# A change to a kernel

A Trainium2 kernel in raw Bass. Each change is traced through the code before it is run; then its result is given, and at the end why.

## The inputs

From the reference program:

~~~python
D_MODEL = 1024
BATCH = 1
SEQ = 2048
DEPTH = 1
DEC_BATCH = 8
DEC_SEQ = 1
PAST_LEN = 4096
PAGE_SIZE = 128
N_META = 16
D_MIX = D_MODEL
D_ATT = D_MIX // 2
D_RNN = D_MIX - D_ATT
HEAD_DIM = 64
N_ATT_HEADS = D_ATT // HEAD_DIM
N_RNN_BLOCKS = 8
RNN_BLOCK = D_RNN // N_RNN_BLOCKS
RNN_CONV = 4
RG_C = 8.0
D_FF = 11 * D_MODEL // 4
FFN_CONV = 3
Q_BLOCK = 128
EPS = 1e-6
ATT_SCALE = HEAD_DIM ** -0.5
FORGET_BIAS_LO = 2.0
FORGET_BIAS_HI = 6.0
D_IN = 3 * D_ATT + N_ATT_HEADS + 2 * D_RNN
SPLIT_IDX = (D_ATT, 2 * D_ATT, 3 * D_ATT, 3 * D_ATT + N_ATT_HEADS, 3 * D_ATT + N_ATT_HEADS + D_RNN)
kernel_name = 'fox_rglru_hymba_decode_step'
~~~

The reference program's inputs, by name, type and shape:

~~~text
x_prompt: float32 [1, 2048, 1024]
x_sample: float32 [8, 1, 1024]
cache_k: float32 [1, 320, 128, 8, 64]
cache_v: float32 [1, 320, 128, 8, 64]
cache_logf: float32 [1, 320, 128, 8]
state_rnn_h: float32 [1, 8, 512]
state_rnn_conv: float32 [1, 8, 3, 512]
state_ffn_conv: float32 [1, 8, 2, 2816]
page_table: int32 [8, 32]
meta_tokens: float32 [16, 1024]
norm_mix: float32 [1, 1024]
w_in: float32 [1, 1024, 2568]
b_forget: float32 [1, 8]
rnn_conv_w: float32 [1, 4, 512]
rnn_conv_b: float32 [1, 512]
w_rg_a: float32 [1, 8, 64, 64]
b_rg_a: float32 [1, 512]
w_rg_x: float32 [1, 8, 64, 64]
b_rg_x: float32 [1, 512]
rg_lambda: float32 [1, 512]
norm_att_out: float32 [1, 512]
norm_rnn_out: float32 [1, 512]
w_out: float32 [1, 1024, 1024]
norm_ffn: float32 [1, 1024]
w_ffn_up: float32 [1, 1024, 5632]
ffn_conv_w: float32 [1, 3, 2816]
ffn_conv_b: float32 [1, 2816]
w_ffn_down: float32 [1, 2816, 1024]
norm_final: float32 [1024]
~~~

## The kernel

This version passes the check below. Parts that the changes do not touch are left out, as marked.

~~~python
from contextlib import ExitStack
import numpy as np
import concourse.bass as bass
from concourse import mybir
F32 = mybir.dt.float32
F32R = mybir.dt.float32r
BF16 = mybir.dt.bfloat16
I32 = mybir.dt.int32
ALU = mybir.AluOpType
ACT = mybir.ActivationFunctionType
AX = mybir.AxisListType
P = 128
DM = 1024
KC = DM // P
DATT = 512
DRNN = 512
NH = 8
HD = 64
# ... lines 19 to 21 left out
NGR = 7
RING = 16
NRS = 3
# ... lines 25 to 31 stand in the diff
NS = 8
TP = 2080
NB = 5
BW = TP // NB
NT = 17
# ... lines 37 to 40 left out
PAGES = 32
DEN_W = 43
NPG = NS * PAGES
NIN = 21
EPS = 1e-6
C_K = DATT
C_V = 2 * DATT
C_F = 3 * DATT
C_XR = C_F + NH
C_GR = C_XR + DRNN
BIG = -1e30
def inner_landed(f):
    return 16 * (f // NGR) + 16 + (32 * 4 * NS + 16 if f % NGR >= 3 else 0)
class Steps:
    def __init__(self, eng, sem):
        self.eng, self.sem, self.base, self.k = eng, sem, 0, 0
    def inc(self, ins):
        ins.then_inc(self.sem, 1)
        self.k += 1
    def settle(self):
        self.eng.wait_ge(self.sem, self.base + self.k)
# ... lines 62 to 80 left out
        end = min((j + 1) * BW, TPR)
# ... lines 82 to 97 left out
def attention_plan(first, last):
    plan = [[] for _ in TILES]
    for n, at in ((0, (0, 2, 3)), (1, (45, 47, 48))):
        if n == 0 and not first or n == 1 and last:
# ... lines 102 to 105 left out
    if not first:
        for t, step in ((1, "evict last"), (2, "row out"), (6, "invert"), (8, "turned"), (12, "spread"), (16, "times"),
                        (18, "store")):
            plan[t].append((step, 0))
    if last:
# ... lines 111 to 158 left out
def build(nc, a, out):
    ctx = ExitStack()
    with ctx:
        def sb(name, shape, dt, stack=ctx):
            return stack.enter_context(nc.sbuf_tensor(name, shape, dt))
# ... lines 164 to 169 left out
        qT = dram("qT", (DATT, TP))
        kT = dram("kT", (DATT, TP))
# ... lines 172 to 177 left out
        qrow = dram("qrow", (NS, DATT))
# ... lines 179 to 183 left out
        onesF = sb("onesF", [P, P], F32)
# ... lines 185 to 188 left out
        rstate = sb("rstate", [P, 4, 3, NS], F32)
# ... lines 190 to 222 left out
        m2 = ExitStack()
        QA = sb("QA", [P, 2, TP], F32R, m2)
        QB = sb("QB", [P, 2, TP], F32R, m2)
        KA = sb("KA", [P, 2, TP], F32R, m2)
        KB = sb("KB", [P, 2, TP], F32R, m2)
        VA = sb("VA", [P, 2, NT, HD + 1], F32, m2)
        PT = sb("PT", [P, 3, BW], F32, m2)
        AO = sb("AO", [P, 2, TP], F32, m2)
        RD = sb("RD", [HD, 2, DEN_W], F32, m2)
        MP = sb("MP", [P, NT, NB], F32, m2)
        MX = sb("MX", [P, NT], F32, m2)
        NM = sb("NM", [P, NT, 66], F32, m2)
        Kpg = sb("Kpg", [P, 4, 2, DATT], F32, m2)
# ... lines 236 to 245 stand in the diff
        dsum = sb("dsum", [P, 2, NH], F32, m2)
        dwide = sb("dwide", [P, 2, P], F32, m2)
        headmask = sb("headmask", [P, DATT], F32, m2)
        od = sb("od", [P, DATT], F32, m2)
# ... lines 250 to 265 stand in the diff
        m2.close()
        m3 = ExitStack()
# ... lines 268 to 277 left out
        fstate = sb("fstate", [P, FC, 2, NS], F32, m3)
# ... lines 279 to 312 left out
        over = sb("over", [P, 6 * KC * P + 4 * P + FC * 4 + FC * 2 * NS + TP + TP + 2 + TP + 2 + 4 * BW + 2 * P - 6 * BW - 2 * FH * P
# ... lines 314 to 319 left out
        PS = ctx.enter_context(nc.psum_tensor("PS", [P, 8, 512], F32))
# ... lines 321 to 362 left out
        go = sem("go")
        phase_end = sem("phase_end")
        c_att = sem("c_att")
        c_att2 = sem("c_att2")
# ... lines 367 to 371 left out
        cb_ok = sem("cb_ok")
# ... lines 373 to 377 left out
        nm = sem("nm")
# ... lines 379 to 390 left out
        nw_ld = sem("nw_ld")
        kp = sem("kp")
        kpp = sem("kpp")
        kd = sem("kd")
        kf = sem("kf")
        mr = sem("mr")
        de = sem("de")
        dn = sem("dn")
        vd = sem("vd")
        df = sem("df")
# ... lines 401 to 403 left out
        kq = sem("kq")
# ... lines 405 to 416 left out
        mix_at = [32 * 4 * NS + 16] * 8 + [24 * NH + 16, 24 * NH + 32]
# ... lines 418 to 452 left out
        def _(e):
            for s in (*x_st, *t_st, *z_st, r_st, r_gate, r_act, r_y, t_pe, t_ev, pv, kf, df, vd, mr, *ao_st, od_s,
# ... lines 455 to 469 left out
            e.dma_start(xin[NMETA:NMETA + NS, 0], a["x_sample"][:, 0, :]).then_inc(x_last, 16)
# ... lines 471 to 484 left out
            def fetch_values(h, v):
# ... lines 486 to 488 left out
                e.dma_start(vnew[:, v], out["v_sample"][0][bass.ds(h, 1), 0].rearrange("o h d -> o (h d)"))\
                    .then_inc(va_ld[v], 16)
# ... lines 491 to 498 stand in the diff
                    at = pgid[0:1, bass.ds(s * PAGES + 2 * g, 8)]
                    _, held[name] = nc.values_load_multi_w_load_instructions(at, engines=(mybir.EngineType.SP,), min_val=0,
                                                                             max_val=npool - 1)
                return held[name][2 * (g % 4):2 * (g % 4) + 2]
            def fetch_pages(name, dst, done, s, g):
                for m, page in enumerate(page_ids(name, s, g)):
                    e.dma_start(dst[:, g % 4, m], a[name][0][bass.ds(page, 1)].rearrange("o p h d -> (o p) (h d)"))\
                        .then_inc(done[g % 4], 16)
            def fetch_keys(s, g):
                e.wait_ge(kpp, 16 * s + g - 3)
                e.sem_inc(go, 1)
                fetch_pages("cache_k", Kpg, kg_ld, s, g)
            def fetch_cached_values(s, g):
                e.wait_ge(vd, 16 * s + g + 1)
                e.sem_inc(go, 1)
                fetch_pages("cache_v", Vpg, vg_ld, s, g)
            def sync_head(i, u, order, more):
                for what, n in order:
# ... lines 517 to 520 left out
                    if what == "values" and more:
                        e.wait_ge(pv, 51 * i + 1)
                        e.sem_inc(go, 1)
                        fetch_values(i + 1, 1 - u)
                    if what == "head" and more > 1:
                        e.wait_ge(prep, 7 * i + 14)
                        e.sem_inc(go, 1)
                        e.wait_ge(dec, i + 3)
                        e.sem_inc(go, 1)
                        fetch_head(i + 2)
                    if what == "query" and more > 1:
                        e.wait_ge(kf, 4 * i + 5)
                        e.sem_inc(go, 1)
# ... lines 534 to 543 left out
            e.wait_ge(c_att2, 1)
# ... lines 545 to 549 left out
            e.dma_start(cnew[:].rearrange("p s h -> p (s h)"),
                        out["logf_sample"][0, :, 0].rearrange("s h -> (s h)").partition_broadcast(P)).then_inc(lf_ld, 16)
# ... lines 552 to 566 left out
            for g in range(8, PAGES // 2):
# ... lines 568 to 570 left out
            e.wait_ge(cb_ok, 1)
# ... lines 572 to 680 left out
            for j in range(NB):
# ... lines 682 to 696 left out
                if j == 0:
# ... lines 698 to 705 left out
                    e.dma_start(gfin[:], a["norm_final"][0].partition_broadcast(P)).then_inc(nf_ld, 16)
# ... lines 707 to 716 left out
        def _(e):
# ... lines 718 to 720 left out
            pool.settle()
            pool.inc(e.affine_select(out=identF[:], in_=identF[:], compare_op=ALU.not_equal, fill=1.0, base=0,
                                     pattern=[[-1, P]], channel_multiplier=1))
            for m in (identB, maskQ, maskK, onesF, triu, rh0, attS):
                pool.inc(e.memset(m[:], 1.0 if m in (onesF, triu) else 0.0))
            pool.settle()
            pool.inc(e.affine_select(out=identB[:], in_=identB[:], compare_op=ALU.not_equal, fill=1.0, base=0,
                                     pattern=[[-1, P]], channel_multiplier=1))
            pool.inc(e.affine_select(out=maskQ[:], in_=maskQ[:], compare_op=ALU.is_ge, fill=BIG, base=0,
                                     pattern=[[-1, P]], channel_multiplier=1))
            pool.inc(e.affine_select(out=maskK[:], in_=maskK[:], compare_op=ALU.is_ge, fill=BIG, base=0,
# ... lines 732 to 734 left out
            def split_w(n, use, u):
# ... lines 736 to 738 left out
                e.sem_inc(go, 1)
                e.tensor_copy(WH[:, u], WR[:, u]).then_inc(w_hi, 1)
                e.wait_ge(w_hi, n + 1)
                e.tensor_tensor(WL[:, u], WR[:, u], WH[:, u].bitcast(F32), ALU.subtract).then_inc(w_lo, 1)
# ... lines 743 to 759 left out
            e.memset(rden[HD:HD + 4], 1.0).then_inc(c_att2, 1)
            e.wait_ge(g_mm, 5 * NIN)
            e.memset(QA[HD:HD + 4, 0].bitcast(F32), 1.0).then_inc(c_att2, 1)
            e.wait_ge(c_att2, 2)
            e.memset(QA[HD:HD + 2, 0].bitcast(F32), 0.0).then_inc(prep, 1)
            e.memset(QA[HD:HD + 4, 1].bitcast(F32), 1.0).then_inc(c_att2, 1)
            e.wait_ge(c_att2, 3)
            def prepare(i, v, first=0, last=7):
# ... lines 768 to 770 left out
                for n in range(first, last):
                    e.wait_ge(prep, own + n)
                    e.sem_inc(go, 1)
# ... lines 774 to 783 left out
                    elif n == 5:
                        e.tensor_tensor(QB[0:HD, v], Qst[0:HD], QB[0:HD, v].bitcast(F32), ALU.subtract).then_inc(prep, 1)
                    else:
                        e.tensor_tensor(KB[HD:P, v], Kst2[HD:P], KB[HD:P, v].bitcast(F32), ALU.subtract)\
                            .then_inc(prep, 1)
            def pool_products(s, v, first, last):
                for g in range(first, last):
                    done = 16 * s + g
                    e.wait_ge(kg_ld[g % 4], 32 * (4 * s + g // 4) + 32)
                    e.wait_ge(nw_ld, 32 * s + 32)
                    if done > 3:
                        e.wait_ge(kd, done - 3)
                    if g == 0 and s:
                        e.wait_ge(kf, 4 * s - 2)
                    if done:
                        e.wait_ge(kpp, done)
                    e.sem_inc(go, 1)
# ... lines 801 to 807 stand in the diff
                e.indirect_dma_start(out=lpage[:, g], out_offset=None,
                                     in_=a["cache_logf"][0].rearrange("n p h -> n (p h)"),
# ... lines 810 to 817 left out
            e.wait_ge(kpp, 8)
            prepare(1, 1, 0, 3)
# ... lines 820 to 836 stand in the diff
            pool_products(1, 1, 0, 16)
            pool_products(2, 0, 0, 4)
# ... lines 839 to 855 left out
            e.wait_ge(kpp, 16 * NS)
# ... lines 857 to 859 left out
            def gain_v(m, u):
# ... lines 861 to 863 left out
                e.sem_inc(go, 1)
                gain = gains[:, 0:KC] if isinstance(m, int) and m < 8 else gains[:, KC:2 * KC]
                e.tensor_tensor(VR[:, u], VR[:, u], gain.unsqueeze(2).to_broadcast([P, KC, P]), ALU.mult)                    .then_inc(v_gn, 1)
            def halve_v(m, u):
# ... lines 868 to 872 left out
                e.sem_inc(go, 1)
                e.tensor_copy(VH[:, u], VR[:, u]).then_inc(v_hi, 1)
                e.wait_ge(v_hi, m + 1)
                e.tensor_tensor(VL[:, u], VR[:, u], VH[:, u].bitcast(F32), ALU.subtract).then_inc(v_lo, 1)
# ... lines 877 to 879 left out
            def norm_low(n):
                c = cols(n, HB)
                e.wait_ge(nhi, n + 1)
                e.tensor_tensor(ML[:, 0:4, c], MF[:, 0:4, c], MH[:, 0:4, c].bitcast(F32), ALU.subtract)\
                    .then_inc(nlo, 1)
            def x2_low(n):
                c = cols(n - 10, HB)
                e.wait_ge(nhi, n + 1)
                e.tensor_tensor(ML[:, :, c], NR[:, n % NRS], MH[:, :, c].bitcast(F32), ALU.subtract).then_inc(nlo, 1)
            def square(k, j, s, first):
# ... lines 890 to 892 left out
                else:
# ... lines 894 to 896 left out
                    e.tensor_tensor(R2[:, cols(j)], R2[:, cols(j)], sqt[:], ALU.add).then_inc(x2_acc, 1)
            pool.inc(e.memset(pick[:], 0.0))
            pool.settle()
# ... lines 900 to 931 left out
            def low_down(n, h):
                e.wait_ge(d_hi, n + 1)
                e.tensor_tensor(DL[h][:], DR[:, h], DH[h][:].bitcast(F32), ALU.subtract).then_inc(d_lo, 1)
# ... lines 935 to 943 left out
        def _(e):
# ... lines 945 to 959 left out
            def empty(t, rows=P):
# ... lines 961 to 965 left out
                e.activation(XH[:, :, t * P:t * P + rows], nrm[:, :, 0:rows], ACT.Copy).then_inc(x_ev, 1)
                e.activation(xst[:, u, :, 0:rows], raw[:, :, 0:rows], ACT.Copy).then_inc(x_ev, 1)
# ... lines 968 to 981 left out
            e.dma_start(rh0[:, :, 0:NS], a["rnn_h"]).then_inc(c_ld, 16)
# ... lines 983 to 985 left out
            def take_tail(ev, slot, stored):
                e.wait_ge(t_pe, ev + 2)
                e.wait_ge(t_st[slot], stored + 1)
                e.activation(TS[0:TAIL, slot, 0], PS[0:TAIL, 5, 0:P], ACT.Copy).then_inc(t_ev, 1)
                e.wait_ge(t_ev, ev + 2)
            lp = out["logf_prompt"][0, 0]
            def store_pair(c, forget=False):
                for j in range(NB):
                    store_block(2 * c + 1, j, xrT[bass.ds(c * P, P), :], z_st)
                    if forget and j == 0:
                        e.wait_ge(l_ax, 1)
                        e.activation(FE[:], FE[:], ACT.Exp, scale=-1.0).then_inc(l_ex, 1)
                    if forget and j == 2:
# ... lines 999 to 1001 left out
                        e.dma_start(out["logf_sample"][0, :, 0, :], FL[NMETA:NMETA + NS, 16]).then_inc(f_st, 16)
# ... lines 1003 to 1005 left out
                e.dma_start(out["rnn_conv_sample"][0][:, 2, bass.ds(c * P, P)],
                            TS[NMETA:NMETA + NS, 0, 0]).then_inc(t_st[0], 16)
                if forget:
# ... lines 1009 to 1011 left out
                    e.activation(sp[:, :, 2], sp[:, :, 1], ACT.Exp, scale=-1.0).then_inc(l_ex, 1)
# ... lines 1013 to 1023 left out
            def take_rows(ev, slot, stored, j, kv, c):
# ... lines 1025 to 1027 left out
                e.activation(TS[0:TAIL, slot, 3], PS[0:TAIL, 5, 3 * P:4 * P], ACT.Copy).then_inc(t_ev, 1)
# ... lines 1029 to 1035 left out
                if j == NB - 1:
                    e.dma_start(one_k[kv][:, f], TS[NMETA:NMETA + NS, slot, 3]).then_inc(t_st[slot], 16)
            def take_states(ev, slot, stored, c):
                e.wait_ge(t_pe, ev + 2)
                e.wait_ge(t_st[slot], stored + 1)
                e.activation(TS[0:TP - TPR + 1, slot, 0], PS[0:TP - TPR + 1, 5, 0:P], ACT.Copy).then_inc(t_ev, 1)
# ... lines 1042 to 1044 left out
                e.dma_start(out["rnn_h_sample"][0][:, f], TS[1:1 + NS, slot, 0]).then_inc(t_st[slot], 16)
            for i in range(2):
# ... lines 1047 to 1052 left out
                for u in range(2):
# ... lines 1054 to 1070 left out
                    e.dma_start(qrow[:, bass.ds(c * P, P)], TS[NMETA:NMETA + NS, slot, 0]).then_inc(t_st[slot], 16)
                    for j in range(NB):
# ... lines 1073 to 1076 left out
                        e.sem_inc(go, 1)
# ... lines 1078 to 1084 left out
                        e.sem_inc(go, 1)
                        e.activation(RW[:, cols(j)], RT[:, 1], ACT.Tanh, bias=sp[:, bass.ds(c, 1), 0],
                                     scale=sp[:, bass.ds(c, 1), 0]).then_inc(r_act, 1)
                        e.activation(RA[:, cols(j)], RT[:, 1], ACT.Exp, bias=sp[:, bass.ds(c, 1), 6],
# ... lines 1089 to 1094 left out
                    for j in range(NB):
# ... lines 1096 to 1099 left out
                        if j == 3:
                            e.wait_ge(r_y, c + 2)
                            e.dma_start(mixT[bass.ds(DATT + c * P, P), :], RX[:, 3:3 + TP]).then_inc(r_st, 16)
# ... lines 1103 to 1105 left out
            e.activation(KA[0:HD, 0], Kst2[0:HD], ACT.Copy).then_inc(prep, 1)
# ... lines 1107 to 1116 left out
            for g in range(2):
                for b in range(2):
                    e.wait_ge(lf_tp, 4 * g + b + 1)
# ... lines 1120 to 1134 stand in the diff
                e.activation(QA[HD:HD + 2, v, 512 * g:512 * g + w], PS[HD:HD + 2, 3 - g % 2, 0:w], ACT.Copy)\
                    .then_inc(na, 1)
            for g in range(NB):
                maxima_row(0, 0, g)
            def evict(i, u, j):
# ... lines 1140 to 1143 left out
                e.activation(AO[0:HD + 1, u, j * BW:j * BW + w], PS[0:HD + 1, 4 + (u + j) % 2, 0:w], ACT.Copy)\
# ... lines 1145 to 1157 left out
            def spread(i, blocks):
                e.wait_ge(rd_ld, 48 * i + 32)
                w = min(blocks * BW, TPR)
                e.dma_start(rden[0:HD, 0:w], rdenT[bass.ds(i, 1), 0:w].rearrange("o n -> (o n)").partition_broadcast(HD))\
# ... lines 1162 to 1170 left out
            def act_head(i, u, plan):
                for t, (j, kt, q0, n, kr) in enumerate(TILES):
# ... lines 1173 to 1175 left out
                    e.activation(PT[0:kr, t % 3, 0:n], PS[0:kr, (u + t) % 2, 0:n], ACT.Exp, scale=0.125).then_inc(ex, 1)
                    for what, n in plan[t - 1] if t else ():
# ... lines 1178 to 1184 left out
                        if what == "evict last":
# ... lines 1186 to 1198 left out
            act_head(7, 1, PLANS[2])
            store_last()
            e.wait_ge(ao_st[0], 16 * 4 + 1)
# ... lines 1202 to 1208 stand in the diff
                e.wait_ge(mix_ld[n], mix_at[n])
                if n == 9:
                    e.wait_ge(na_s, 1)
# ... lines 1212 to 1217 left out
            def norm_high(n):
                c = cols(n, HB)
                e.wait_ge(nst, n + 1)
                e.activation(MH[:, :, c], MF[:, :, c], ACT.Copy).then_inc(nhi, 1)
# ... lines 1222 to 1225 left out
            def x2_high(n):
                e.wait_ge(nr_ld[n % NRS], rows_landed(n))
                e.wait_ge(u_mm, 35 + (n - 10) // 2 + 1)
                e.activation(MH[:, :, cols(n - 10, HB)], NR[:, n % NRS], ACT.Copy).then_inc(nhi, 1)
# ... lines 1230 to 1261 left out
            def act_up(i, u):
# ... lines 1263 to 1266 left out
                for j in range(NB):
# ... lines 1268 to 1270 left out
                    if j == 1:
                        e.wait_ge(tt_pe, f + 2)
                        e.wait_ge(tt_st[u], 32 * i + 1)
                        e.activation(TT[:, u], PS[0:TAIL, 7, 0:P], ACT.Copy).then_inc(tt_ev, 1)
# ... lines 1275 to 1277 left out
                        e.dma_start(out["ffn_conv_sample"][0][:, 1, bass.ds(f * P, P)], TT[NMETA:NMETA + NS, u])\
# ... lines 1279 to 1288 left out
            def split_down(n, h):
# ... lines 1290 to 1292 left out
                e.activation(DH[h][:], DR[:, h], ACT.Copy).then_inc(d_hi, 1)
            def inner_high(j, q):
# ... lines 1295 to 1298 left out
                e.activation(GH[:, f % RING], GR[f % NGR], ACT.Copy).then_inc(gg_hi, 1)
            def take_sum(n, oc, v):
                e.wait_ge(y_tp, n + 2)
                e.sem_inc(go, 1)
# ... lines 1303 to 1305 left out
                one = bass.ds(oc, 1)
                e.wait_ge(y_tk, n + 1)
                e.sem_inc(go, 1)
                for m in range(3):
                    e.activation(ysq[:, m], src[:, m], ACT.Square, accum_out=yq[:, m, one])
                e.activation(ysq[0:TAIL, 3], src[0:TAIL, 3], ACT.Square, accum_out=yq[0:TAIL, 3, one]).then_inc(y_tk, 1)
# ... lines 1312 to 1316 left out
            def final_store(j):
                yp = out["y_prompt"][0]
                for m, (o, w) in enumerate(rows_of):
# ... lines 1320 to 1324 left out
                    if hi < w:
                        e.dma_start(out["y_sample"][:, 0, :], YT[hi:hi + NS, m]).then_inc(y_st, 16)
# ... lines 1327 to 1367 left out
        def _(e):
# ... lines 1369 to 1378 left out
            def low(t, rows=P):
# ... lines 1380 to 1383 left out
                e.tensor_tensor(XL[:, :, c], nrm[:, :, 0:rows], XH[:, :, c].bitcast(F32),
                                ALU.subtract).then_inc(x_lo, 1)
# ... lines 1386 to 1427 left out
            def decay_sums():
# ... lines 1429 to 1440 left out
                e.scalar_tensor_tensor(out=lo.bitcast(F32R), in0=FE[:], scalar=-8.0, in1=hi, op0=ALU.mult,
                                       op1=ALU.subtract).then_inc(f_dv, 1)
# ... lines 1443 to 1492 left out
            for i in range(2):
                for u in range(2):
# ... lines 1495 to 1497 left out
                    one = bass.ds(c, 1)
# ... lines 1499 to 1502 left out
                    for j in range(NB):
# ... lines 1504 to 1509 left out
                        if j == 0:
                            e.wait_ge(r_ld, 16 * c + 16)
                            e.wait_ge(r_act, 22 * c + 1)
                            g_steps.inc(e.tensor_scalar(r[:], x[:, 0:TP], tap(0), tap(4), ALU.mult, ALU.add))
                            g_steps.settle()
                        elif j < 4:
                            g_steps.inc(e.scalar_tensor_tensor(out=r[:], in0=x[:, j:j + TP], scalar=tap(j), in1=r[:],
                                                               op0=ALU.mult, op1=ALU.add))
                            g_steps.settle()
                        else:
                            g_steps.inc(e.tensor_scalar(r[:, smp], rstate[:, one, 0, :].rearrange("p o s -> p (o s)"),
                                                        tap(0), tap(4), ALU.mult, ALU.add))
                            g_steps.settle()
                            for k in (1, 2):
                                g_steps.inc(e.scalar_tensor_tensor(
                                    out=r[:, smp], in0=rstate[:, one, k, :].rearrange("p o s -> p (o s)"),
                                    scalar=tap(k), in1=r[:, smp], op0=ALU.mult, op1=ALU.add))
                                g_steps.settle()
                            e.scalar_tensor_tensor(out=r[:, smp], in0=x[:, 3 + TPR:3 + TPR + NS], scalar=tap(3),
                                                   in1=r[:, smp], op0=ALU.mult, op1=ALU.add).then_inc(r_conv, 1)
                    def times_one_plus_a(j):
# ... lines 1531 to 1533 left out
                        g_steps.inc(e.scalar_tensor_tensor(out=xj, in0=al[:, cols(j)], scalar=1.0, in1=xj,
                                                           op0=ALU.add, op1=ALU.mult))
                    for j in range(NB):
# ... lines 1537 to 1542 left out
                        e.scalar_tensor_tensor(out=x[:, 3 + j * BW:3 + (j + 1) * BW], in0=RT[:, 0], scalar=1.0,
                                               in1=r[:, cols(j)], op0=ALU.add, op1=ALU.mult).then_inc(r_u, 1)
                        if j:
                            times_one_plus_a(j - 1)
                    for j in range(NB):
# ... lines 1548 to 1550 left out
                        if j == 0:
                            times_one_plus_a(NB - 1)
                            e.wait_ge(r_act, 22 * c + 22)
                            g_steps.settle()
                            g_steps.inc(e.tensor_tensor(x[:, 3:3 + TP], x[:, 3:3 + TP], w[:], ALU.mult))
                            g_steps.settle()
                        elif j == 1:
                            e.tensor_tensor_scan(w[:, 0:TPR], al[:, 0:TPR], x[:, 3:3 + TPR], 0.0, ALU.mult, ALU.add)
                            e.tensor_tensor(w[:, TPR:TP], al[:, TPR:TP], rh0[:, one, :].rearrange("p o s -> p (o s)"),
                                            ALU.mult).then_inc(r_h, 1)
                            e.wait_ge(r_h, c + 1)
                            e.tensor_tensor(w[:, TPR:TP], w[:, TPR:TP], x[:, 3 + TPR:3 + TP], ALU.add)\
# ... lines 1563 to 1576 left out
            g_steps.inc(e.memset(NM[:], 0.0))
            e.memset(VA[:, 0, :, HD:HD + 1], 1.0).then_inc(c_att, 1)
            g_steps.settle()
            def piece_max(i, p, banks):
                qt, pc, k0, n, rows, _ = PIECES[p]
                e.wait_ge(mm_mx, 45 * i + p + 1)
                e.tensor_reduce(MP[0:rows, qt, pc:pc + 1], PS[0:rows, banks[p % len(banks)], 0:n], AX.X, ALU.max).then_inc(mx, 1)
# ... lines 1584 to 1597 stand in the diff
                if p in EARLY:
                    if p == EARLY[0]:
                        e.wait_ge(phase_end, 4)
                    page_scores(0, 0, EARLY.index(p))
            g_steps.inc(e.memset(segm, 1.0))
            g_steps.settle()
            g_steps.inc(e.memset(segm.rearrange("p (s g) -> p s g", g=PAGES)[:, :, 0], 0.0))
            g_steps.settle()
            e.sem_inc(on, 5)
            e.wait_ge(lf_ev, 8)
            incl = AO[:, 1, 0:NPG * NH]
# ... lines 1609 to 1659 stand in the diff
                    e.reciprocal(RD[0:rows, 1, 0:w], RD[0:rows, 0, 0:w]).then_inc(rd, 1)
                def times(i, u, w):
                    e.wait_ge(rd_ld, 48 * i + 48)
# ... lines 1663 to 1693 left out
                            times(*((i, u, (NB - 1) * BW) if n else (i - 1, 1 - u, TPR)))
            def sample_invert(s):
                e.wait_ge(df, s + 2)
# ... lines 1697 to 1703 stand in the diff
                e.scalar_tensor_tensor(out=od[:], in0=PS[:, 7, :], scalar=dinv[:, 0:1], in1=headmask[:],
                                       op0=ALU.mult, op1=ALU.mult).then_inc(od_s, 1)
            def sample_keep(s):
                e.wait_ge(av, s + 1)
                e.tensor_copy(attS[:, :, bass.ds(s, 1)], PS[:, 7, 0:4].unsqueeze(2)).then_inc(at_s, 1)
# ... lines 1709 to 1718 left out
            e.wait_ge(rd, 2 * NH + 2)
            e.wait_ge(pv, 51 * NH + 2)
            e.tensor_tensor(AO[0:HD, 1, at], AO[0:HD, 1, at], PS[0:HD, 6, 0:LASTP], ALU.mult).then_inc(on, 1)
            e.wait_ge(at_s, NS + 1)
# ... lines 1723 to 1729 stand in the diff
            def norm_invert(n):
                e.wait_ge(nrs, n + 1)
                e.reciprocal(NG[:, n % 2], NG[:, n % 2]).then_inc(nrc, 1)
            def norm_apply(n):
# ... lines 1734 to 1736 left out
                e.tensor_tensor(x, x, gain.unsqueeze(2).to_broadcast([P, 2, KC // 2, HB]), ALU.mult).then_inc(nst, 1)
            def norm_low(n):
                c = cols(n, HB)
                e.wait_ge(nhi, n + 1)
                e.tensor_tensor(ML[:, 4:8, c], MF[:, 4:8, c], MH[:, 4:8, c].bitcast(F32), ALU.subtract)\
                    .then_inc(nlo_dve, 1)
            def add_first_residual(k):
# ... lines 1744 to 1746 left out
                e.tensor_tensor(XS[:, s], XS[:, s], PS[:, s, 0:BW], ALU.add).then_inc(u_ev, 1)
            def add_residual(m, j):
                e.wait_ge(u_mm, 5 * m + j + 1)
                e.wait_ge(xs_ld[j], 16 * m + 16)
                e.tensor_tensor(XS[:, j], XS[:, j], PS[:, j, 0:BW], ALU.add).then_inc(u_ev, 1)
            def x2_low(n):
                c = cols(n - 10, HB)
                e.wait_ge(nhi, n + 1)
                e.tensor_tensor(ML[:, :, c], NR[:, n % NRS], MH[:, :, c].bitcast(F32), ALU.subtract).then_inc(nst, 1)
# ... lines 1756 to 1788 left out
            g_steps.settle()
            with e.Fori(0, FC // 2) as i:
                g_steps.start(i, 2 * (2 * NB + 3 + NB))
                for u in range(2):
                    f = 2 * i + u
                    one = bass.ds(f, 1)
                    def tap(k):
                        return ftab[:, one, k]
                    def state(k):
                        return fstate[:, one, k, :].rearrange("p o s -> p (o s)")
                    def convolve(j):
# ... lines 1800 to 1805 left out
                        g_steps.inc(e.tensor_scalar(d, x[:, o:o + BW], tap(0), tap(3), ALU.mult, ALU.add))
                        g_steps.settle()
                        g_steps.inc(e.scalar_tensor_tensor(out=d, in0=x[:, o + 1:o + 1 + BW], scalar=tap(1), in1=d,
                                                           op0=ALU.mult, op1=ALU.add))
                        g_steps.settle()
                        ins = e.scalar_tensor_tensor(out=d, in0=x[:, o + 2:o + 2 + BW], scalar=tap(2), in1=d,
                                                     op0=ALU.mult, op1=ALU.add)
                        if j == NB - 1:
# ... lines 1814 to 1821 left out
                            ins = e.scalar_tensor_tensor(out=d, in0=x[:, 2 + TPR:2 + TPR + NS], scalar=tap(2), in1=d,
                                                         op0=ALU.mult, op1=ALU.add)
                        ins.then_inc(gcv, 1)
# ... lines 1825 to 1855 left out
            def add_x2(n, v):
                e.wait_ge(dk, 22 * n + 22)
                e.wait_ge(yx_ld[v], yx0 + 8 * (n - v) + 16)
                e.tensor_tensor(YX[:, v], YX[:, v], PS[:, v, 0:BW], ALU.add).then_inc(y_ev, 1)
            def final_apply(j):
                e.wait_ge(y_tk, 8 * j + 9)
                e.tensor_reduce(yr[:], yq[:], AX.X, ALU.add).then_inc(y_rc, 1)
# ... lines 1863 to 1892 left out
        def _(e):
# ... lines 1894 to 1932 left out
            def forget_step(j):
# ... lines 1934 to 1940 left out
                if j == 2:
# ... lines 1942 to 1945 left out
                    e.matmul(PS[:, 7, 0:NT * NH], onesF[:], flat, start=True, stop=True).then_inc(f_tp, 1)
# ... lines 1947 to 1971 left out
            for i in range(2):
                for u in range(2):
# ... lines 1974 to 2005 left out
                    e.sem_inc(go, 1)
# ... lines 2007 to 2011 left out
            def max_piece(i, v, p, banks):
# ... lines 2013 to 2025 left out
                    d = min(P, n)
                    mm = e.matmul(o[:, n - d:n], identB[0:rows, 0:rows], maskQ[0:rows, 0:d], start=False, stop=True)
# ... lines 2028 to 2034 stand in the diff
                for t in range(4 * g, min(4 * g + 4, NT)):
                    w = min(P, TP - t * P)
                    mm = e.transpose(PS[0:HD + 2, 3 - g % 2, (t % 4) * P:(t % 4) * P + w], NM[0:w, t, :],
# ... lines 2038 to 2047 left out
            def cached_sums(g):
                e.wait_ge(lf_ev, 4 * g + 2)
                for b in range(2):
                    e.matmul(PS[:, 4 + 2 * b, :], triu[:], xtp[:, 512 * b:512 * b + 512], start=True, stop=True)
                    e.matmul(PS[:, 5 + 2 * b, :], onesF[:], xtp[:, 512 * b:512 * b + 512], start=True, stop=True)\
# ... lines 2053 to 2066 left out
            def turn_max(s, v, bank):
                e.wait_ge(kf, 4 * s + 4)
                if bank == 6:
                    e.wait_ge(mx, 45 * s + 45)
# ... lines 2071 to 2077 stand in the diff
                def scores(t):
                    j, kt, q0, n, kr = TILES[t]
                    if t == 0:
# ... lines 2081 to 2092 left out
                def values(t):
# ... lines 2094 to 2097 left out
                            e.wait_ge(va_ld[u], 24 * (i - u) + 48)
                    e.wait_ge(ex, 51 * i + t + 5)
                    o = q0 - j * BW
                    e.matmul(PS[0:HD + 1, 4 + (u + j) % 2, o:o + n], VA[0:kr, u, kt], PT[0:kr, t % 3, 0:n], start=(kt == 0),
                             stop=t in ENDS).then_inc(pv, 1)
                def weight_sum():
                    e.wait_ge(dn, 2 * i + 2)
                    e.wait_ge(at_s, i + 1)
                    e.sem_inc(go, 1)
                    e.matmul(PS[:, 7, 0:1], dwide[:, u], onesF[:, 0:1], start=True, stop=True).then_inc(df, 1)
                def pages(g):
# ... lines 2109 to 2126 stand in the diff
                scores(0)
                for t in range(len(TILES)):
# ... lines 2129 to 2131 left out
                    for what, n in plan[t]:
                        if what == "columns":
                            sample_columns(i - 1 + n)
                        if what == "piece":
                            if n == 2 and plan is not PLANS[0]:
                                e.wait_ge(kf, 4 * i + 5)
# ... lines 2138 to 2148 left out
            def sample_columns(s):
                e.wait_ge(od_s, 2 * s + 3)
                for c in range(4):
                    mm = e.matmul(PS[:, 7, c:c + 1], od[:, c * P:(c + 1) * P], onesF[:, 0:1], start=True, stop=True)
# ... lines 2153 to 2159 left out
            e.matmul(PS[0:HD, 6, 0:LASTP], onesF[HD:HD + 1, 0:HD], AO[HD:HD + 1, 0, 0:LASTP], start=True, stop=True)\
                .then_inc(pv, 1)
            e.wait_ge(pv, 51 * NH + 2)
            e.wait_ge(df, NS + 1)
            e.wait_ge(av, NS)
            e.sem_inc(phase_end, 1)
            e.wait_ge(phase_end, 8)
            def norm_total(n):
# ... lines 2168 to 2170 left out
                for q in range(KC // 2):
                    for g in range(4):
                        o = n * HB + (g % 2) * QW
                        mm = e.matmul(PS[32 * g:32 * g + 32, 5, 0:QW], onesF[:, 0:32],
# ... lines 2175 to 2183 left out
            def x2_total(j):
                e.wait_ge(x2_acc, NT + 35 + j + 1)
                e.wait_ge(nrs, max(10 + j - 1, 10))
                e.matmul(PS[:, 5 + j % 2, 0:BW], onesF[:], R2[:, cols(j)], start=True, stop=True).then_inc(nmm, 1)
# ... lines 2188 to 2235 left out
            def values_chunk(f, u):
                e.wait_ge(v_lo, 2 * f + 10)
                for j in range(NB):
                    dense(9 + 2 * f, 1, j)
                    if j == 0:
                        e.wait_ge(u_ev, 5 * (8 + 2 * f) + 10)
                        e.wait_ge(tt_ev, f + 1)
                        e.sem_inc(go, 1)
# ... lines 2244 to 2257 left out
            def turn_sum(n, v):
# ... lines 2259 to 2261 left out
                e.sem_inc(go, 1)
# ... lines 2263 to 2346 left out
~~~

## The check

Each version is built for the chip and then run in the instruction-level simulator with its race detector on. The run must end, and the outputs must be finite and agree with the reference within bounds. A version can fail by a data race, a semaphore race, a deadlock, NaN or inf, wrong values, a read of memory that it has not written, or a refusal by the build. The simulator fills memory that was never written with NaN and refuses most reads of bytes that still belong to an earlier tile.

## Change 1, to the kernel above

~~~diff
--- before.py
+++ after.py
@@ -25,7 +25,7 @@
 NMETA = 16
 NXI = 4
 NREAL = 2072
-KEEP = 368
+KEEP = 304
 NHN = 3
 SEQ = 2048
 TPR = NMETA + SEQ
@@ -236,10 +236,8 @@
         Vpg = sb("Vpg", [P, 4, 2, DATT], F32, m2)
         prod = sb("prod", [P, 4, 2, DATT], F32, m2)
         cnew = sb("cnew", [P, NS, NH], F32, m2)
-        vnew = sb("vnew", [1, 2, DATT], F32, m2)
-        scw = sb("scw", [P, 2, PAGES + 3, NH], F32, m2)
-        sc = scw[:, :, 0:PAGES, :]
-        sn = sb("sn", [P, 2, NH], F32, m2)
+        scw = sb("scw", [P, 2, 1 + PAGES + 3, NH], F32, m2)
+        sc = scw[:, :, 0:1 + PAGES, :]
         mloc = sb("mloc", [P, 2, NH], F32, m2)
         mtop = sb("mtop", [NH, 1], F32, m2)
         mdiag = sb("mdiag", [NH, NH], F32, m2)
@@ -250,16 +248,17 @@
         dinv = sb("dinv", [P, 1], F32, m2)
         pgid = sb("pgid", [1, NPG], I32, m2)
         pgcol = sb("pgcol", [P, 2], I32, m2)
-        qb = sb("qb", [P, 2, DATT], F32, m2)
+        cb = sb("cb", [P, NS, 1 + PAGES, NH], F32, m2)
         gap = sb("gap", [P, KEEP], F32, m2)
         rden = sb("rden", [P, TP], F32, m2)
         Kst2 = sb("Kst2", [P, TP], F32, m2)
-        cb = sb("cb", [P, NPG, NH], F32, m2)
-        gap2 = sb("gap2", [P, TP - NPG * NH], F32, m2)
+        qb = sb("qb", [P, 2, DATT], F32, m2)
+        knb = sb("knb", [1, 2, DATT], F32, m2)
+        gap2 = sb("gap2", [P, TP - 4 * DATT], F32, m2)
         Qst = sb("Qst", [P, TP], F32, m2)
-        knb = sb("knb", [P, 2, DATT], F32, m2)
+        vnew = sb("vnew", [1, 2, DATT], F32, m2)
         ctot = Vpg[:, 2:4].rearrange("p a b n -> p (a b n)")
-        cwith = cb[:].rearrange("p s h -> p h s")
+        cwith = cb[:, :, 1:1 + PAGES, :].rearrange("p s g h -> p h s g")
         lpage = AO[:, 1, 0:NPG * NH].rearrange("p (g n) -> p g n", g=2)
         segm = Vpg[:, 0:2].rearrange("p a b n -> p (a b n)")
         xtp = VA[:, 1].rearrange("p t d -> p (t d)")
@@ -491,8 +490,7 @@
             def fetch_query(s, v):
                 one = bass.ds(s, 1)
                 e.dma_start(qb[:, v], qrow[one, :].rearrange("o n -> (o n)").partition_broadcast(P)).then_inc(nw_ld, 16)
-                e.dma_start(knb[:, v], out["k_sample"][0][one, 0].rearrange("o h d -> (o h d)").partition_broadcast(P))\
-                    .then_inc(nw_ld, 16)
+                e.dma_start(knb[:, v], out["k_sample"][0][one, 0].rearrange("o h d -> o (h d)")).then_inc(nw_ld, 16)
             held = {}
             def page_ids(name, s, g):
                 if g % 4 == 0:
@@ -801,7 +799,8 @@
                     e.tensor_tensor(prod[:, g % 4], Kpg[:, g % 4], qb[:, v].unsqueeze(1).to_broadcast([P, 2, DATT]),
                                     ALU.mult).then_inc(kpp, 1)
             e.wait_ge(phase_end, 4)
-            e.memset(scw[:, :, PAGES:PAGES + 3, :], 0.0).then_inc(c_att2, 1)
+            e.memset(scw[:, :, 1 + PAGES:1 + PAGES + 3, :], 0.0).then_inc(c_att2, 1)
+            e.memset(scw[:, :, 0, :], 0.0).then_inc(c_att2, 1)
             e.memset(headmask[:], 1.0).then_inc(c_att2, 1)
             e.wait_ge(pg_ld, 32)
             for g in range(2):
@@ -820,17 +819,17 @@
             e.wait_ge(prep, 10)
             pool_products(0, 0, 8, 16)
             e.wait_ge(kpp, 16)
-            e.wait_ge(c_att2, 5)
+            e.wait_ge(c_att2, 6)
             for q in range(4):
                 rows = headmask[q * 32:q * 32 + 32]
                 e.affine_select(out=rows, in_=rows, compare_op=ALU.is_ge, fill=0.0, base=0,
                                 pattern=[[1, DATT]], channel_multiplier=-HD).then_inc(c_att2, 1)
-            e.wait_ge(c_att2, 9)
+            e.wait_ge(c_att2, 10)
             for q in range(4):
                 rows = headmask[q * 32:q * 32 + 32]
                 e.affine_select(out=rows, in_=rows, compare_op=ALU.is_ge, fill=0.0, base=HD - 1,
                                 pattern=[[-1, DATT]], channel_multiplier=HD).then_inc(c_att2, 1)
-            e.wait_ge(c_att2, 13)
+            e.wait_ge(c_att2, 14)
             e.wait_ge(cb_ok, 1)
             prepare(1, 1, 3, 7)
             e.wait_ge(prep, 14)
@@ -1120,15 +1119,14 @@
                     e.activation(xtp[:, 512 * b:512 * b + 512], PS[:, b, :], ACT.Copy).then_inc(lf_ev, 1)
                 for b in range(2):
                     e.wait_ge(lf_tp, 4 * g + b + 3)
-                    for m, view in ((0, cwith), (1, ctot.rearrange("p (h s) -> p h s", h=NH))):
-                        ins = e.activation(view[:, 4 * b:4 * b + 4, P * g:P * g + P],
-                                           PS[:, 4 + 2 * b + m, :].rearrange("p (h s) -> p h s", h=4), ACT.Copy)
+                    for m, view in ((0, cwith), (1, ctot.rearrange("p (h s g) -> p h s g", h=NH, g=PAGES))):
+                        ins = e.activation(view[:, 4 * b:4 * b + 4, 4 * g:4 * g + 4],
+                                           PS[:, 4 + 2 * b + m, :].rearrange("p (h s g) -> p h s g", h=4, g=PAGES), ACT.Copy)
                     ins.then_inc(lf_ev, 1)
             def sample_exp(s, v):
                 e.wait_ge(kf, 4 * s + 5)
                 e.sem_inc(go, 1)
                 e.activation(sc[:, v], sc[:, v], ACT.Exp).then_inc(de, 1)
-                e.activation(sn[:, v], sn[:, v], ACT.Exp).then_inc(de, 1)
             def maxima_row(i, v, g):
                 w = min(512, TP - 512 * g)
                 e.wait_ge(nt, 5 * i + g + 1)
@@ -1202,7 +1200,7 @@
             e.wait_ge(ao_st[1], 16 * 5 + 1)
             e.wait_ge(na, 5 * NH)
             e.wait_ge(ex, 51 * NH + 4)
-            e.wait_ge(de, 2 * NS)
+            e.wait_ge(de, NS)
             e.sem_inc(phase_end, 1)
             e.wait_ge(phase_end, 8)
             def norm_square(n):
@@ -1584,14 +1582,11 @@
                 if p == len(PIECES) - 1:
                     e.wait_ge(mx, 45 * i + 45)
                     e.tensor_reduce(MX[:], MP[:], AX.X, ALU.max).then_inc(nm, 1)
-                    e.wait_ge(nm, 3 * i + 1)
+                    e.wait_ge(nm, 2 * i + 1)
                     e.tensor_scalar(NM[:, :, HD].bitcast(F32R), MX[:], -1.0, None, ALU.mult).then_inc(nm, 1)
-                    e.wait_ge(nm, 3 * i + 2)
-                    e.scalar_tensor_tensor(out=NM[:, :, HD + 1].bitcast(F32R), in0=MX[:], scalar=-1.0, in1=NM[:, :, HD],
-                                           op0=ALU.mult, op1=ALU.subtract).then_inc(nm, 1)
             def page_scores(s, v, g):
                 e.wait_ge(kpp, 16 * s + g + 1)
-                e.tensor_reduce(sc[:, v, 2 * g:2 * g + 2, :], prod[:, g % 4].rearrange("p b (h d) -> p b h d", d=HD), AX.X,
+                e.tensor_reduce(sc[:, v, 1 + 2 * g:3 + 2 * g, :], prod[:, g % 4].rearrange("p b (h d) -> p b h d", d=HD), AX.X,
                                 ALU.add).then_inc(kd, 1)
             for p in range(len(PIECES)):
                 piece_max(0, p, (2, 3))
@@ -1609,51 +1604,48 @@
             g_steps.inc(e.tensor_tensor_scan(incl, segm, ctot, 0.0, ALU.mult, ALU.add))
             g_steps.settle()
             e.wait_ge(lf_ld, 16)
-            last = incl.rearrange("p (h s g) -> p s h g", h=NH, g=PAGES)[:, :, :, PAGES - 1]
-            g_steps.inc(e.tensor_tensor(cnew[:], cnew[:], last, ALU.add))
+            last = incl[0:1].rearrange("p (h s g) -> p s h g", h=NH, g=PAGES)[:, :, :, PAGES - 1]
+            g_steps.inc(e.memset(cb[:, :, 0, :], -BIG))
+            g_steps.settle()
+            g_steps.inc(e.tensor_tensor(cb[0:1, :, 0, :], cnew[0:1], last, ALU.add))
             g_steps.settle()
             g_steps.inc(e.tensor_tensor(incl, incl, ctot, ALU.subtract))
             g_steps.settle()
-            e.tensor_tensor(cb[:].rearrange("p s h -> p h s"), incl.rearrange("p (h s) -> p h s", h=NH),
-                            cwith, ALU.add).then_inc(cb_ok, 1)
+            for h in range(NH):
+                ins = e.tensor_tensor(cwith[:, h], incl.rearrange("p (h s g) -> p h s g", h=NH, g=PAGES)[:, h], cwith[:, h],
+                                      ALU.add)
+            ins.then_inc(cb_ok, 1)
             e.memset(VA[:, 1, :, HD:HD + 1], 1.0).then_inc(c_att, 1)
             e.wait_ge(cb_ok, 1)
             def scores_end(s, v):
                 e.wait_ge(kd, 16 * s + 16)
-                p = prod[:, 0, 0]
-                e.tensor_tensor(p, knb[:, v], qb[:, v], ALU.mult).then_inc(kp, 1)
+                if s == 0:
+                    e.wait_ge(c_att2, 6)
+                p = prod[0:1, 0, 0]
+                e.tensor_tensor(p, knb[:, v], qb[0:1, v], ALU.mult).then_inc(kp, 1)
                 e.wait_ge(kp, s + 1)
-                e.tensor_reduce(sn[:, v], p.rearrange("p (h d) -> p h d", d=HD), AX.X, ALU.add).then_inc(kf, 1)
-                e.scalar_tensor_tensor(out=sc[:, v], in0=sc[:, v], scalar=0.125, in1=cb[:, bass.ds(s * PAGES, PAGES), :],
-                                       op0=ALU.mult, op1=ALU.subtract).then_inc(kf, 1)
+                e.tensor_reduce(scw[0:1, v, 0, :], p.rearrange("p (h d) -> p h d", d=HD), AX.X, ALU.add).then_inc(kf, 1)
+                e.wait_ge(kf, 4 * s + 2)
+                e.scalar_tensor_tensor(out=sc[:, v], in0=sc[:, v], scalar=0.125, in1=cb[:, s], op0=ALU.mult,
+                                       op1=ALU.subtract).then_inc(kf, 1)
                 e.wait_ge(kf, 4 * s + 3)
-                e.scalar_tensor_tensor(out=sn[:, v], in0=sn[:, v], scalar=0.125,
-                                       in1=cnew[:, bass.ds(s, 1), :].rearrange("p o h -> p (o h)"),
-                                       op0=ALU.mult, op1=ALU.subtract).then_inc(kq, 1)
-                e.tensor_reduce(mloc[:, v], sc[:, v].rearrange("p g h -> p h g"), AX.X, ALU.max).then_inc(kq, 1)
-                e.wait_ge(kq, 5 * s + 2)
-                e.tensor_tensor(mloc[:, v], mloc[:, v], sn[:, v], ALU.max).then_inc(kf, 1)
+                e.tensor_reduce(mloc[:, v], sc[:, v].rearrange("p g h -> p h g"), AX.X, ALU.max).then_inc(kf, 1)
             def sample_top(s, bank):
                 e.wait_ge(mr, 2 * s + 2)
                 e.tensor_reduce(mtop[:], PS[0:NH, bank, 0:P], AX.X, ALU.max).then_inc(kq, 1)
-                e.wait_ge(kq, 5 * s + 3)
+                e.wait_ge(kq, 2 * s + 1)
                 e.tensor_scalar(mdiag[:], identF[0:NH, 0:NH], mtop[:, 0:1], None, ALU.mult).then_inc(kq, 1)
             def scores_less(s, v, bank):
                 most = PS[:, bank, P:P + NH]
                 e.wait_ge(mr, 2 * s + 3)
-                e.tensor_tensor(sc[:, v], sc[:, v], most.unsqueeze(1).to_broadcast([P, PAGES, NH]), ALU.subtract)\
-                    .then_inc(kq, 1)
-                e.tensor_tensor(sn[:, v], sn[:, v], most, ALU.subtract).then_inc(kf, 1)
+                e.tensor_tensor(sc[:, v], sc[:, v], most.unsqueeze(1).to_broadcast([P, 1 + PAGES, NH]),
+                                ALU.subtract).then_inc(kf, 1)
             def sample_sums(s, v):
-                e.wait_ge(de, 2 * s + 2)
-                e.sem_inc(go, 1)
+                e.wait_ge(de, s + 1)
                 e.tensor_reduce(dsum[:, v], sc[:, v].rearrange("p g h -> p h g"), AX.X, ALU.add).then_inc(dn, 1)
                 e.wait_ge(dn, 2 * s + 1)
-                e.sem_inc(go, 1)
-                e.scalar_tensor_tensor(out=dwide[:, v].rearrange("p (a h) -> p a h", h=NH),
-                                       in0=sn[:, v].unsqueeze(1).to_broadcast([P, P // NH, NH]), scalar=1.0 / P,
-                                       in1=dsum[:, v].unsqueeze(1).to_broadcast([P, P // NH, NH]),
-                                       op0=ALU.mult, op1=ALU.add).then_inc(dn, 1)
+                e.tensor_copy(dwide[:, v].rearrange("p (a h) -> p a h", h=NH),
+                              dsum[:, v].unsqueeze(1).to_broadcast([P, P // NH, NH])).then_inc(dn, 1)
             def dve_head(i, u, plan):
                 def invert(i, rows, w):
                     e.wait_ge(rd_ld, 48 * i + 16)
@@ -1697,7 +1689,7 @@
                 e.reciprocal(dinv[:], PS[:, 7, 0:1]).then_inc(od_s, 1)
             def sample_divide(s):
                 if isinstance(s, int) and s == 0:
-                    e.wait_ge(c_att2, 13)
+                    e.wait_ge(c_att2, 14)
                 e.wait_ge(vd, 16 * s + 20)
                 e.wait_ge(od_s, 2 * s + 2)
                 e.sem_inc(go, 1)
@@ -1723,7 +1715,7 @@
             e.wait_ge(on, 5 * NH + 5)
             e.wait_ge(kf, 4 * NS + 1)
             e.wait_ge(dn, 2 * NS)
-            e.wait_ge(nm, 3 * NH)
+            e.wait_ge(nm, 2 * NH)
             e.sem_inc(phase_end, 1)
             e.wait_ge(phase_end, 8)
             e.sem_inc(u_ev, 5)
@@ -2028,7 +2020,7 @@
                 mm.then_inc(mm_mx, 1)
             def maxima_rows(i, g):
                 if g == 0:
-                    e.wait_ge(nm, 3 * i + 3)
+                    e.wait_ge(nm, 2 * i + 2)
                 if g >= 2:
                     e.wait_ge(na, 5 * i + g - 1)
                 e.sem_inc(go, 1)
@@ -2071,7 +2063,7 @@
                 e.sem_inc(go, 1)
                 e.transpose(PS[0:NH, bank, 0:P], mloc[:, v], identF[:]).then_inc(mr, 1)
             def spread_max(s, bank):
-                e.wait_ge(kq, 5 * s + 4)
+                e.wait_ge(kq, 2 * s + 2)
                 e.sem_inc(go, 1)
                 e.matmul(PS[:, bank, P:P + NH], onesF[0:NH, :], mdiag[:], start=True, stop=True).then_inc(mr, 1)
             def pe_head(i, u, plan):
@@ -2109,18 +2101,18 @@
                     if g == 0:
                         e.wait_ge(od_s, 2 * i + 2)
                         if isinstance(i, int) and i == 0:
-                            e.wait_ge(c_att2, 5)
+                            e.wait_ge(c_att2, 6)
                     for b in (2 * g, 2 * g + 1):
                         e.wait_ge(vg_ld[b % 4], 32 * (4 * i + b // 4) + 32)
                     ends = g == PAGES // 4 - 1
                     if ends:
                         e.wait_ge(va_ld[u], 24 * (i - u) + 48)
                         e.sem_inc(go, 1)
-                        e.matmul(PS[0:NH, 7, :], sn[0:1, u, :], vnew[:, u], start=False, stop=False)
+                        e.matmul(PS[0:NH, 7, :], scw[0:1, u, 0, :], vnew[:, u], start=False, stop=False)
                     for c in range(4):
                         page = 4 * g + c
                         mm = e.matmul(PS[32 * c:32 * c + 32, 7, :],
-                                      scw[:, u, page:page + 4, :].rearrange("p a h -> p (a h)"),
+                                      scw[:, u, 1 + page:5 + page, :].rearrange("p a h -> p (a h)"),
                                       Vpg[:, (page // 2) % 4, page % 2], start=(g == 0), stop=ends)
                         if c % 2:
                             mm.then_inc(vd, 1)
~~~

### Trace

1. The diff, in order:
 - `KEEP` goes from 368 to 304.
 - `vnew`, `sn`, `qb`, `cb` and `knb` move, shrink or vanish. `scw` gains a leading slot, `sc` covers 33 slots, and `cwith` becomes a 4-D view.
 - `fetch_query` fills a one-row `knb`.
 - Pool adds a memset of `scw` slot 0, and `c_att2` targets rise by one.
 - ACT copies to `cwith`/`ctot` get an explicit page dimension, and the second exp goes (`de` halves).
 - `nm` goes from three to two per head, so the low half of the negated maximum goes.
 - `page_scores` shifts by one slot, and the `cb` build changes.
 - `scores_end`, `sample_top`, `scores_less` and `sample_sums` change (`kf`, `kq`, `dn`).
 - PE reads slot 0 for the new token and slots `1+page` for the pages.

2. Layout, in words per partition. Ahead of `gap`: `vnew` −1024, `scw` +16 (2·8), `sn` −16, `qb` −1024, `cb` +8·33·8 = +2112. The sum is +64 and `KEEP` drops 64, so `rden` and `Kst2` do not move. After `Kst2` there was 2048 + (2080−2048) = 2080; now it is 1024+1024+32 = 2080. `Qst` stays. Then `knb` 1024 becomes `vnew` 1024. A one-row tensor reserves its bytes on all partitions, so the total is equal.

3. Do the moved tensors meet earlier or later tenants? `cb` now sits ahead of `gap`. Its ACT writers follow `lf_tp`, which follows the gather into `lpage` that Pool issues after `e.wait_ge(phase_end, 4)`. The DVE memset of `cb` slot 0 follows DVE's own `phase_end` wait in the `EARLY` branch. `qb`, `knb` and `vnew` are filled by SP DMAs; the SP lines around the first fetch, and the start of the next phase's loads, are left out. What lay under these addresses before and after is not printed, so nothing is decided against them.

4. `c_att2`. Increments: `rden` 1, `QA` 2 and 3, `scw` tail 4, slot 0 5, `headmask` 6, first selects 10, second selects 14. The changed or added waits are 6, 10, 14 on Pool, 6 in `scores_end`, 6 in `pages`, 14 in `sample_divide`. Each total needs every earlier increment, so completion order among 4 to 6 does not matter. They close.

5. Slot 0 contents. Who writes it on partitions 1 to 127 before the first read? The memset writes 0, and `if s == 0: e.wait_ge(c_att2, 6)` holds `scores_end`. Then 0·0.125 − 1e30 = −1e30 (`-BIG` is 1e30), the subtraction of the top leaves about −1e30, and exp gives 0. The next use of that `v` starts from this 0, so the value repeats. Partition 0 is rewritten by the reduce each time. No NaN and no stray weight.

6. `kf` starts at 1. For s=0: reduce 2, scaled subtract 3, maximum 4, `scores_less` 5. For s=7: 30, 31, 32, 33. The new `e.wait_ge(kf, 4 * s + 2)` orders the slot-0 write before the scale, and 4s+3 orders the scale before the maximum. These are needed, since the Trainium skill's VectorE page says the drain does not make a same-engine read-after-write safe. `turn_max` at 4s+4, exp at 4s+5, Pool's 4s−2 and the final 33 all agree.

7. `kq` starts at 0, now two per sample: top 2s+1, diagonal 2s+2; `spread_max` waits 2s+2. `de` is one per sample: `sample_sums` waits s+1, the end waits 8. `dn` keeps two: reduce 2s+1, copy 2s+2. All match. The removed `go` increments signal no printed wait.

8. `nm`: `MX` gives 2i+1, the negation 2i+2, `maxima_rows` waits 2i+2, the end waits 16. Is row `HD+1` now unwritten? `g_steps.inc(e.memset(NM[:], 0.0))` fills it and no printed line writes it again, so it transposes to 0. The rounded maximum is a common offset of one query row in numerator and denominator, so it cancels.

9. `cb` indexing. ACT writes `view[:, 4*b:4*b+4, 4*g:4*g+4]`: 4 heads, 4 samples, 32 pages, three free dimensions; the old range P·g..P·g+128 is the same four samples. The DVE sum runs per head with two free dimensions. Slot 0 is memset, settled, then written on partition 0 from `cnew[0:1]` plus the last inclusive sum; `last` is read before `incl -= ctot`, with a settle between. `cb_ok` rides the last of eight in-order adds, and the DVE itself waits on it. The extra settled step moves only the running count of `g_steps`.

10. `cb[:, s]` uses a plain index where neighbours use `bass.ds`. If `s` is a loop value this rests on the indexing code, which the page does not settle; the Trainium skill does not say. It stays a residual build risk.

11. New-token products: `knb[:, v]`, `qb[0:1, v]` and `prod[0:1,0,0]` are each [1,512] at partition 0. `nw_ld` still gets two DMAs of 16 per sample, and Pool waits for 32s+32 before producing the `kpp` behind `kd`. Pool's reuse of `prod` slot 0 waits for the reduce at 4s+2.

12. Sums and PE. `dsum` reduces 33 slots, with the new token present on partition 0 only; the ones-matmul over partitions counts it once, replacing the old sn/P on 128 partitions. Page operands: page 0 reads slots 1..4, page 31 reads 32..35, inside 36, and slots 33..35 are zeroed. `scw[0:1,u,0,:]` against `vnew` is [1,8] by [1,512] at partition 0. Exp precedes it through `de`, `dn`, `df` and then `od_s` 2i+2. The next write of that slot is by DVE two samples on, as with `sn`, behind `sample_divide`'s `vd` 16s+20.

13. Every counter and value closes. The riskiest new access is slot 0 on partitions 1..127, closed by `e.wait_ge(c_att2, 6)` and the 1e30 memset of `cb`. What remains is the unseen timing of the moved DMA targets and the plain `cb[:, s]` index. The forecast is a pass.

Verdict before the run: it passes the check (chance of passing: 75 in 100).

### Result

The version passed the check. It also gave the right result on a Trainium2 chip.

## Why change 1 passed

A near version was refused by the build:

~~~text
AssertionError: matmul: the stationary operand (lhsT) lowers to [[16, 128], [0, 16], [1, 8]], which must be a [K, M] pattern with exactly one free dimension (got 3 dims including the partition dim); slice or rearrange lhsT so its free dims merge (the compiler back end: "RHS AP can only have one free dimension")
  line 1880, in build: @block.tensor
  line 2142, in _: pe_head(0, 0, PLANS[0])
  line 2134, in pe_head: weight_sum()
  line 2095, in weight_sum: e.matmul(PS[:, 7, 0:1], dsum[:, u].unsqueeze(1).to_broadcast([P, P // NH, NH]), onesF[:, 0:1], start=True, stop=True).then_inc(df, 1)
~~~

From that version to this one:

~~~diff
--- before.py
+++ after.py
@@ -26,5 +26,5 @@
 NXI = 4
 NREAL = 2072
-KEEP = 560
+KEEP = 304
 NHN = 3
 SEQ = 2048
@@ -243,4 +243,5 @@
         mdiag = sb("mdiag", [NH, NH], F32, m2)
         dsum = sb("dsum", [P, 2, NH], F32, m2)
+        dwide = sb("dwide", [P, 2, P], F32, m2)
         headmask = sb("headmask", [P, DATT], F32, m2)
         od = sb("od", [P, DATT], F32, m2)
@@ -1643,4 +1644,7 @@
                 e.wait_ge(de, s + 1)
                 e.tensor_reduce(dsum[:, v], sc[:, v].rearrange("p g h -> p h g"), AX.X, ALU.add).then_inc(dn, 1)
+                e.wait_ge(dn, 2 * s + 1)
+                e.tensor_copy(dwide[:, v].rearrange("p (a h) -> p a h", h=NH),
+                              dsum[:, v].unsqueeze(1).to_broadcast([P, P // NH, NH])).then_inc(dn, 1)
             def dve_head(i, u, plan):
                 def invert(i, rows, w):
@@ -1711,5 +1715,5 @@
             e.wait_ge(on, 5 * NH + 5)
             e.wait_ge(kf, 4 * NS + 1)
-            e.wait_ge(dn, NS)
+            e.wait_ge(dn, 2 * NS)
             e.wait_ge(nm, 2 * NH)
             e.sem_inc(phase_end, 1)
@@ -2090,8 +2094,8 @@
                              stop=t in ENDS).then_inc(pv, 1)
                 def weight_sum():
-                    e.wait_ge(dn, i + 1)
+                    e.wait_ge(dn, 2 * i + 2)
                     e.wait_ge(at_s, i + 1)
                     e.sem_inc(go, 1)
-                    e.matmul(PS[:, 7, 0:1], dsum[:, u].unsqueeze(1).to_broadcast([P, P // NH, NH]), onesF[:, 0:1], start=True, stop=True).then_inc(df, 1)
+                    e.matmul(PS[:, 7, 0:1], dwide[:, u], onesF[:, 0:1], start=True, stop=True).then_inc(df, 1)
                 def pages(g):
                     if g == 0:
~~~

The easiest place to break was the denominator operand of `weight_sum`. The change drops the new token's separate term, so `dsum` alone now holds the total, and feeding it to the matmul by broadcast looks free.

The near version did that: `dsum[:, u].unsqueeze(1).to_broadcast([P, P // NH, NH])` as lhsT. The message lowers it to `[[16, 128], [0, 16], [1, 8]]`: 128 partitions, 16 repeats with step 0, then 8 heads. Those two free dimensions cannot merge, and the message requires exactly one. That rule comes from the message.

This version keeps the repetition on VectorE: `e.tensor_copy(dwide[:, v].rearrange(...), dsum[:, v].unsqueeze(1).to_broadcast(...))`. PE then reads `dwide[:, u]`, 128 adjacent columns in one free dimension. `e.wait_ge(dn, 2 * s + 1)` orders the copy after the reduce, and PE's `e.wait_ge(dn, 2 * i + 2)` orders the matmul after the copy.

The sum itself is right because slot 0 of `scw` is zeroed before first use and `cb[:, :, 0, :]` is 1e30 off partition 0. There exp gives 0, and the new token counts once. Dropping the low half of the negated maximum is sound, since numerator and denominator share that offset.

The trace in hindsight. Recounted: the space change is −1024+16−16−1024+2112 = 64, balanced by `KEEP`; `kf` for s=7 runs 30 to 33; page 31 reads slots 32 to 35 of 36.

Steps 5, 6, 7 and 12 carry the forecast: the masked slot, the counters and the single count of the new token. Step 7 met the `dwide` copy only as a count, and step 12 checked the page and slot-0 operands but not the form of the denominator's lhsT, the place where the near version was refused.

Step 3 rested on left-out SP lines for the moved DMA targets, and step 10 left `cb[:, s]` open. The result settles that the build takes that index and that the check and a chip run found no fault from the move.

To carry over. When a change alters how a matmul's stationary operand is formed, write out its lowered pattern and check that the free dimensions merge into one; a step-0 broadcast over a group of columns does not, so it cannot be lhsT as it stands; here it is copied out first.
